# A change to a kernel

A Trainium2 kernel in raw Bass. Each change is traced through the code before it is run; then its result is given, and at the end why.

## The inputs

From the reference program:

~~~python
D_MODEL = 1024
BATCH = 1
SEQ = 512
DEPTH = 1
EXPAND = 2
D_MIX = EXPAND * D_MODEL
HEAD_DIM = 64
D_SSM = D_MIX // 2
D_ATT = D_MIX - D_SSM
H_SSM = D_SSM // HEAD_DIM
H_ATT = D_ATT // HEAD_DIM
SSM_GROUPS = 2
SSM_HPG = H_SSM // SSM_GROUPS
D_STATE = 128
CONV_K = 4
CONV_DIM = D_SSM + 2 * SSM_GROUPS * D_STATE
SSD_CHUNK = 128
DT_MIN = 0.001
DT_MAX = 0.1
ATT_BLOCK = 128
N_EXPERT_GROUPS = 4
EXPERTS_PER_GROUP = 8
N_EXPERTS = N_EXPERT_GROUPS * EXPERTS_PER_GROUP
D_EXPERT = D_MODEL // 4
TOP_K_IN_GROUP = 2
EPS = 1e-6
OFF_Z = 0
OFF_XBC = OFF_Z + D_SSM
OFF_DT = OFF_XBC + CONV_DIM
OFF_Q = OFF_DT + H_SSM
OFF_K = OFF_Q + D_ATT
OFF_V = OFF_K + D_ATT
OFF_F = OFF_V + D_ATT
IN_COLS = OFF_F + H_ATT
kernel_name = "hybrid_ssd_fox_hmoe"
_drawn_inputs = setup_inputs
def setup_inputs(seed: int = 0) -> dict:
    key = jax.random.key(seed)
    ks = jax.random.split(key, 24)
    f32 = jnp.float32
    nrm = lambda k, shp, sc: (jax.random.normal(k, shp, f32) * sc).astype(f32)
    gain = lambda k, shp: 1.0 + 0.05 * jax.random.normal(k, shp, f32)
    dt0 = jnp.exp(jax.random.uniform(ks[5], (DEPTH, H_SSM), f32, np.log(DT_MIN), np.log(DT_MAX)))
    return {
        "x": jax.random.normal(ks[0], (BATCH, SEQ, D_MODEL), f32),
        "norm_mix_w": gain(ks[1], (DEPTH, D_MODEL)),
        "w_in": nrm(ks[2], (DEPTH, D_MODEL, IN_COLS), D_MODEL ** -0.5),
        "conv_w": nrm(ks[3], (DEPTH, CONV_K, CONV_DIM), CONV_K ** -0.5),
        "conv_b": nrm(ks[4], (DEPTH, CONV_DIM), 0.01),
        "dt_bias": dt0 + jnp.log(-jnp.expm1(-dt0)),
        "a_log": jnp.log(jax.random.uniform(ks[6], (DEPTH, H_SSM), f32, 1.0, 16.0)),
        "d_skip": gain(ks[7], (DEPTH, H_SSM)),
        "ssm_norm_w": gain(ks[8], (DEPTH, D_SSM)),
        "q_norm_w": gain(ks[9], (DEPTH, HEAD_DIM)),
        "k_norm_w": gain(ks[10], (DEPTH, HEAD_DIM)),
        "fox_f_bias": 3.0 + 0.5 * jax.random.normal(ks[11], (DEPTH, H_ATT), f32),
        "att_out_norm_w": gain(ks[12], (DEPTH, D_ATT)),
        "w_out": nrm(ks[13], (DEPTH, D_MIX, D_MODEL), D_MIX ** -0.5),
        "norm_ffn_w": gain(ks[14], (DEPTH, D_MODEL)),
        "w_router_group": nrm(ks[15], (DEPTH, D_MODEL, N_EXPERT_GROUPS), D_MODEL ** -0.5),
        "b_router_group": nrm(ks[16], (DEPTH, N_EXPERT_GROUPS), 0.01),
        "w_router_expert": nrm(ks[17], (DEPTH, D_MODEL, N_EXPERTS), D_MODEL ** -0.5),
        "b_router_expert": nrm(ks[18], (DEPTH, N_EXPERTS), 0.01),
        "w_expert_gate": nrm(ks[19], (DEPTH, N_EXPERTS, D_MODEL, D_EXPERT), D_MODEL ** -0.5),
        "w_expert_up": nrm(ks[20], (DEPTH, N_EXPERTS, D_MODEL, D_EXPERT), D_MODEL ** -0.5),
        "w_expert_down": nrm(ks[21], (DEPTH, N_EXPERTS, D_EXPERT, D_MODEL), D_EXPERT ** -0.5),
    }
def setup_inputs(seed=0):
    import zlib
    import numpy as np
    out = dict(_drawn_inputs(seed))
    spreads = {}
    factors = {'conv_b': 4.764, 'b_router_group': 7.827, 'b_router_expert': 6.448}
    for name, (base, spread) in spreads.items():
        noise = np.random.default_rng([zlib.crc32(name.encode()), seed]).standard_normal(out[name].shape)
        drawn = base * np.exp(spread * noise) if base else spread * noise
        out[name] = __import__('jax').numpy.asarray(drawn.astype(out[name].dtype))
    for name, factor in factors.items():
        out[name] = (out[name] * factor).astype(out[name].dtype)
    return out
~~~

## The kernel

This version passes the check below. Parts that the changes do not touch are left out, as marked.

~~~python
from contextlib import ExitStack
import concourse.bass as bass
from concourse import mybir
ALU = mybir.AluOpType
ACT = mybir.ActivationFunctionType
AX = mybir.AxisListType.X
F32 = mybir.dt.float32
F32R = mybir.dt.float32r
BF16 = mybir.dt.bfloat16
I32 = mybir.dt.int32
P = 128
D = 1024
T = 512
TC = T // P
KC = D // P
H = 16
HD = 64
DS = 1024
CONV_K = 4
OFF_Z, OFF_XBC = 0, DS
OFF_DT = OFF_XBC + DS + 512
OFF_Q = OFF_DT + H
OFF_K = OFF_Q + DS
OFF_V = OFF_K + DS
OFF_F = OFF_V + DS
NG, NEG = 4, 8
NE = NG * NEG
DE = 256
EPS = 1e-6
MASKED = -1e30
CAP = 64
NPAIR = NE // 2
ROUNDS = T // CAP
NO_ROW = 4 * T
BLK = 512
RAW = 6
HL = 10
BLOCKS = ([("xbc", 2), ("xbc", 0), ("xbc", 1), ("z", 0), ("z", 1), ("q", 0), ("q", 1), ("k", 0), ("k", 1),
           ("v", 0), ("v", 1), ("so", 0), ("so", 1), ("ao", 0), ("ao", 1)])
NSLOT = len(BLOCKS) * KC
N_XBC, N_Z, N_QK, N_V, N_SO, N_AO, N_END = 0, 12, 20, 36, 44, 52, 60
SSD_OUT = {3: (0, 1, 2), 4: (3, 4, 5), 5: (6, 7)}
FEAT = [8, 9, 10, 11, 0, 1, 2, 3, 4, 5, 6, 7]
TRANSPOSED = [n for n in range(12) if FEAT[n] < 10]
T_X, T_QK, T_SY, T_P, T_AY, T_XN, T_END = 8, 18, 34, 42, 106, 114, 122
NU = TC * H
CV_MIX, CV_SSM, CV_ATT, CV_TAP, CV_CB, CV_Q, CV_K, CV_N = 0, 8, 16, 24, 72, 84, 85, 86
def hybrid_layer(nc, x, norm_mix_w, w_in, conv_w, conv_b, dt_bias, a_log, d_skip, ssm_norm_w, q_norm_w, k_norm_w,
# ... lines 49 to 51 left out
    xn_dram = nc.dram_tensor("xn_rows", [T, D], F32).ap()
    slots_dram = nc.dram_tensor("slots", [T * NE, 4], I32).ap()
    slots_by_pos = slots_dram.rearrange("(s e) w -> s (e w)", e=NE)
    with ExitStack() as ctx:
        uid = [0]
        def sb(name, shape, dt=F32, where=ctx):
            return where.enter_context(nc.sbuf_tensor("s_" + name, shape, dt))
        def overlay(name, kbytes, *groups):
            got = {}
            for group in groups:
                with ExitStack() as inner:
                    for n, shape, dt in group:
                        got[n] = sb(n, shape, dt, inner)
            sb(name, [P, kbytes * 256])
            return got
        sems = {}
        def sem(name):
            if name not in sems:
                sems[name] = ctx.enter_context(nc.semaphore(name))
            return sems[name]
# ... lines 72 to 83 left out
        m.update(overlay("region_s", 51,
                         [("hTl", [P, KC, T], F32R), ("Btm", [P, TC, 256], F32), ("BC", [P, 4, T], F32),
                          ("up", [P, 2, T + 3], F32), ("acc", [P, 2, T], F32), ("xs", [P, 2, T], F32), ("dtfT", [P, T // 2], F32)],
                         [("pad_s", [P, 28 * 256], F32), ("dec", [P, 2, BLK], F32), ("M", [P, 2, BLK], F32), ("Xs", [P, DS], F32),
                          ("Hst", [P, DS], F32), ("y", [P, DS], F32), ("yo", [P, BLK], F32), ("cbs", [P, 256], F32)],
                         [("pad_y", [P, 16 * 256], F32), ("syTh", [P, KC, T], F32R), ("syTl", [P, KC, T], F32R)],
                         [("gu0", [P, 2, 2, KC, DE], F32), ("dn0", [P, 2, 2, D], F32)]))
        m.update(overlay("region_t", 14,
                         [("sq", [P, BLK], F32), ("qn", [P, 2, BLK], F32), ("slot_init", [P, 512], I32),
                          ("wdtf", [P, KC, 32], F32), ("cb3", [P, TC, 96], BF16), ("vecs", [CV_N, P], F32)]
                         + [(n, [P, TC, 32], F32) for n in ("u", "ab", "ew", "w1", "rw", "cor", "res")],
                         [("Pe", [P, 3, T], F32), ("PT", [P, 2, T], F32), ("yTf", [P, 2, T], F32)],
                         [("wffn", [P, D], F32), ("lgT", [P, T // 2], F32), ("wr", [P, KC, NG + NE], F32), ("lg", [P, TC, NG + NE], F32),
                          ("gsel", [P, TC, NG, NEG], F32), ("E12", [P, 2, TC, NE], F32), ("t12", [P, 2, TC, NE], F32)]
# ... lines 98 to 101 left out
                         ))
        m.update(overlay("region_z", 16, [("zs", [P, TC, D], F32)], [("dn3", [P, 2, 2, D], F32)]))
        zs = m["zs"]
        ident, tri, stri, ones = (sb(n, [P, P]) for n in ("ident", "tri", "stri", "ones"))
        ident_b, mask_ssd, mask_att = (sb(n, [P, P], BF16) for n in ("ident_b", "mask_ssd", "mask_att"))
# ... lines 107 to 117 left out
        ssq, rln, rx = (sb(n, [P, 4]) for n in ("ssq", "rln", "rx"))
        yss, yln, rs_s = (sb(n, [P, 4]) for n in ("yss", "yln", "rs_s"))
        ass, aln, rs_a = (sb(n, [P, 4]) for n in ("ass", "aln", "rs_a"))
        fss, fln, rf = (sb(n, [P, 4]) for n in ("fss", "fln", "rf"))
# ... lines 122 to 138 left out
        ps = [ctx.enter_context(nc.psum_tensor(f"bank{i}", [P, 512], F32)) for i in range(8)]
# ... lines 140 to 142 left out
        Btm, BC, up, acc, xs = m["Btm"], m["BC"], m["up"], m["acc"], m["xs"]
        dec, M, Xs, Hst, y, yo, cbs = (m[n] for n in ("dec", "M", "Xs", "Hst", "y", "yo", "cbs"))
        Pe, PT, yTf = m["Pe"], m["PT"], m["yTf"]
        V = X
        wdtf, cb3, vecs, u, ab, ew, w1, rw, cor, res = (
# ... lines 148 to 150 left out
        def heads(ap, n=HD):
            return ap.rearrange("p (h d) -> p h d", d=n)
        def over(ap, *shape):
            return ap.unsqueeze(len(ap.shape)).broadcast_to(list(shape))
        def slot_source(i):
            kind, j = BLOCKS[i // KC]
            k = i % KC
            if kind in ("so", "ao"):
                r = (DS if kind == "ao" else 0) + k * P
                return w_out[r:r + P, j * BLK:(j + 1) * BLK]
            c = {"xbc": OFF_XBC, "z": OFF_Z, "q": OFF_Q, "k": OFF_K, "v": OFF_V}[kind] + j * BLK
            return w_in[k * P:(k + 1) * P, c:c + BLK]
        def pass_read(eng, n):
            if n < N_Z:
                eng.wait_ge(sem("up_copied"), n + 1)
            elif n < N_QK:
                eng.wait_ge(sem("z_silu"), n - N_Z + 1)
            elif n < N_V:
                eng.wait_ge(sem("qk_scaled"), n - N_QK + 1)
            elif n < N_SO:
                eng.wait_ge(sem("v_copied"), n - N_V + 1)
            else:
                eng.wait_ge(sem("residual_added"), n - N_SO + 1)
        def slot_read(eng, i):
            b, k = divmod(i, KC)
            if k < KC - 1:
                eng.wait_ge(sem("slot_used"), b * (KC - 1) + k + 1)
            else:
                eng.wait_ge(sem("pass_done"), 4 * b + 4)
        def low_made(eng, what, i):
            eng.wait_ge(sem(f"{what}_low_{'dve' if i % 2 else 'pool'}"), i // 2 + 1)
        def low_part(eng, what, i, low, full, high):
            eng.wait_ge(sem(what + "_high"), i + 1)
            eng.tensor_tensor(low, full, high.bitcast(F32), ALU.subtract)\
                .then_inc(sem(f"{what}_low_{'dve' if i % 2 else 'pool'}"), 1)
        def weight_low(eng, i):
            low_part(eng, "w", i, wl[:, i % HL, :], raw[:, i % RAW, :], wh[:, i % HL, :])
        def input_low(eng, k):
            low_part(eng, "hT", k, hTl[:, k, :], hTf[:, k, :], hTh[:, k, :])
        def output_low(eng, k, group):
            hi, lo = ((m["syTh"], m["syTl"]), (m["ayTh"], m["ayTl"]))[group]
            low_part(eng, "yT", group * KC + k, lo[:, k, :], yTf[:, k % 2, :], hi[:, k, :])
        def slots_after(n):
            b, j = divmod(n, 4)
            first = b * KC + HL
            took = range(first, first + KC - 1) if j == 2 else range(first + KC - 1, first + KC) if j == 3 else ()
            return [i for i in took if i < NSLOT]
# ... lines 198 to 212 left out
        def xnT_stored(eng, k):
            eng.wait_ge(sem("xnT_stored_act" if k % 2 == 0 else "xnT_stored_dve"), k // 2 + 1)
        def pt_stored(eng, v):
            eng.wait_ge(sem("pt_stored_act" if v % 2 == 0 else "pt_stored_dve"), v // 2 + 1)
        def tbank(i):
            return ps[2 + i % 2]
        def load_weight_slot(sp, i):
            if i >= RAW:
                low_made(sp, "w", i - RAW)
            sp.dma_start(raw[:, i % RAW, :], slot_source(i)).then_inc(sem(f"raw_in{i % RAW}"), 16)
        def gate_up_buffer(p, r4):
            if isinstance(p, int) and p < 3:
                return p, 2
            return (0, p + 1) if r4 % 2 else (1, p)
        def down_buffer(p, r4):
            if isinstance(p, int) and p < 4:
                return p, 2
            return (0, p - 1) if r4 % 2 else (1, p)
        def load_gate_up(sp, p, b, wrap=False, parts=(0, 1, 2, 3)):
            e = p % NPAIR if wrap else p
            for half in range(2):
                for which, w in ((0, w_expert_gate), (1, w_expert_up)):
                    if 2 * half + which not in parts:
                        continue
                    src = w[0][bass.ds(e + half * NPAIR, 1)].rearrange("e (k p) f -> p (e k) f", p=P)
                    sp.dma_start(m[f"gu{b}"][:, half, which, :, :], src).then_inc(sem(f"gu_in{b}"), 16)
        def load_down(sp, p, b, wrap=False):
            e = p % NPAIR if wrap else p
            for half in range(2):
                src = w_expert_down[0][bass.ds(e + half * NPAIR, 1)].rearrange("e (k p) n -> p (e k) n", p=P)
                sp.dma_start(m[f"dn{b}"][:, half, :, :], src).then_inc(sem(f"dn_in{b}"), 16)
        def load_experts(sp, p, b, free, wrap=False):
            sp.wait_ge(sem("gate_up_done"), free)
            load_gate_up(sp, p, b, wrap)
            sp.wait_ge(sem("down_done"), free)
            load_down(sp, p, b, wrap)
        def experts(eng, expert):
            for r in range(4):
                expert(r, r, first=r < 2)
            with eng.Fori(1, NPAIR // 4) as it:
                for r in range(4):
                    expert(it * 4 + r, r)
            eng.wait_ge(sem("most_known"), 1)
            over_cap = eng.value_load(most_i[0:1, 0:1])
            with eng.If(over_cap > CAP):
                with eng.Fori(NPAIR // 4, ROUNDS * NPAIR // 4) as it:
                    for r in range(4):
                        expert(it * 4 + r, r)
        block = ctx.enter_context(nc.Block())
        @block.sync
        def _(sp):
# ... lines 264 to 278 left out
            sp.wait_ge(sem("sy_transposed"), KC)
            sp.wait_ge(sem("y_squared"), TC)
            sp.dma_start(zs[:, :, :], x.rearrange("(c p) d -> p c d", p=P)).then_inc(sem("residual_in"), 16)
            for i in range(N_AO // 4 * KC, NSLOT):
                load_weight_slot(sp, i)
# ... lines 284 to 294 left out
            for c in range(TC):
                sp.wait_ge(sem("residual_added"), 12 + c + 1)
                sp.dma_start(out[c * P:(c + 1) * P, :], zs[:, c, :]).then_inc(sem("out_stored"), 16)
            sp.wait_ge(sem("xn_transposed"), KC)
            sp.wait_ge(sem("xn_out"), 16 * TC)
# ... lines 300 to 327 left out
        def _(pool):
            count = [0]
            def step():
                count[0] += 1
                return count[0]
# ... lines 333 to 381 left out
            def lows(first, end):
                for i in range(first, end, 2):
                    weight_low(pool, i)
            for k in range(0, KC, 2):
                input_low(pool, k)
            def scaled_x(c):
                if c < TC - 1:
                    if c:
                        pool.wait_ge(sem("state_done"), 2 * c)
                    pool.tensor_tensor(heads(Xs[:]), heads(X[:, c, :]), over(dte[:, c, :], P, H, HD), ALU.mult)\
                        .then_inc(sem("x_to_end"), 1)
                if c:
                    pool.wait_ge(sem("gated"), c)
                pool.tensor_tensor(heads(y[:]), heads(X[:, c, :]), over(dskip[:], P, H, HD), ALU.mult)\
                    .then_inc(sem("y_skip"), 1)
            def gate(c):
                pool.wait_ge(sem("y_whole"), 2 * c + 2)
                pool.wait_ge(sem("z_silu"), TC + c + 1)
                pool.tensor_tensor(zs[:, c, :], y[:], zs[:, c, :], ALU.mult).then_inc(sem("gated"), 1)
            lows(0, KC * 5)
            pool.wait_ge(sem("scales_known"), 1)
            pool.wait_ge(sem("x_rows"), 10)
            pool.wait_ge(sem("dskip_in"), 16)
            scaled_x(0)
            lows(KC * 5, KC * 6)
            for c in range(TC - 1):
                gate(c)
                lows(KC * (6 + c), KC * (7 + c))
                scaled_x(c + 1)
            lows(KC * 9, KC * 10)
            gate(TC - 1)
            lows(KC * 10, KC * 10 + HL)
            for k in range(0, KC, 2):
                output_low(pool, k, 0)
            lows(KC * 10 + HL, KC * 13 + HL)
            for k in range(0, KC, 2):
                output_low(pool, k, 1)
            lows(KC * 13 + HL, NSLOT)
            pool.wait_ge(sem("slots_cleared"), 16)
            pool.wait_ge(sem("payload_ready"), 1)
            for k in range(2):
                for c in range(TC):
                    pool.indirect_dma_start(
                        out=slots_dram[:, :], out_offset=bass.IndirectOffsetOnAxis(ap=dest_i[:, k, c:c + 1], axis=0),
                        in_=pay[:, k, c, :], in_offset=None).then_inc(sem("slots_moved"), 16)
            pool.wait_ge(sem("slots_moved"), 16 * (2 * TC))
            pool.wait_ge(sem("xn_out"), 16 * TC)
            def held(n):
                pool.wait_ge(sem("pool_seq"), n + count[0])
                pool.tensor_tensor(spare[0:1, 0:1], ones[0:1, 0:1], ones[0:1, 0:1], ALU.mult).then_inc(sem("pool_seq"), 1)
            def gather(p, r4, n):
                j = r4 % 2
                if r4 >= 2 or not isinstance(p, int):
                    pool.wait_ge(sem("xg_transposed"), p - 1)
                if not isinstance(p, int):
                    pool.wait_ge(sem(f"rows_out{j}"), (p - j) * 8 - 16)
                    pool.wait_ge(sem("y_scaled_act"), p - 3)
                    pool.wait_ge(sem("y_scaled_dve"), p - 3)
                held(n)
                pool.tensor_copy(slot[:, r4, :], slots[:, bass.ds(p, 1), :].rearrange("p a w -> p (a w)"))\
                    .then_inc(sem("pool_seq"), 1)
                held(n + 2)
                pool.indirect_dma_start(out=m["xg"][:, j, :], out_offset=None, in_=xn_dram[:, :],
                                        in_offset=bass.IndirectOffsetOnAxis(ap=slot[:, r4, 0:1], axis=0))\
                    .then_inc(sem(f"xg_in{j}"), 16)
            def gather_more(p, r4, n, row):
                j, e = r4 % 2, p % NPAIR
                pool.wait_ge(sem("xg_transposed"), p - 1)
                pool.wait_ge(sem(f"rows_out{j}"), (p - j) * 8)
                pool.wait_ge(sem("y_scaled_act"), p - 1)
                pool.wait_ge(sem("y_scaled_dve"), p - 1)
                held(n)
                for half in range(2):
                    pool.dma_start(slot[half * CAP:(half + 1) * CAP, r4, :],
                                   slots_by_pos[bass.ds(row, CAP), bass.ds((e + half * NPAIR) * 4, 4)])\
                        .then_inc(sem(f"slot_in{j}"), 16)
                pool.wait_ge(sem(f"slot_in{j}"), (p - j) * 16 - NPAIR * 16 + 32)
                held(n + 1)
                pool.indirect_dma_start(out=m["xg"][:, j, :], out_offset=None, in_=xn_dram[:, :],
                                        in_offset=bass.IndirectOffsetOnAxis(ap=slot[:, r4, 0:1], axis=0))\
                    .then_inc(sem(f"xg_in{j}"), 16)
            def scatter(p, r4, n):
                j = r4 % 2
                if not isinstance(p, int) or p:
                    pool.wait_ge(sem(f"rows_out{1 - j}"), (p + j) * 8)
                pool.wait_ge(sem("y_scaled_act"), p + 1)
                pool.wait_ge(sem("y_scaled_dve"), p + 1)
                held(n)
                pool.indirect_dma_start(out=out[:, :], out_offset=bass.IndirectOffsetOnAxis(ap=slot[:, r4, 1:2], axis=0),
                                        in_=m["yrow"][:, j, :], in_offset=None, bounds_check=T - 1, oob_is_err=False,
                                        compute_op=ALU.add).then_inc(sem(f"rows_out{j}"), 16)
            pool.wait_ge(sem("most_known"), 1)
            for half in range(2):
                pool.dma_start(slots[half * CAP:(half + 1) * CAP, :, :].rearrange("p e w -> p (e w)"),
                               slots_by_pos[0:CAP, half * NPAIR * 4:(half + 1) * NPAIR * 4]).then_inc(sem("slots_moved"), 16)
            pool.wait_ge(sem("slots_moved"), 16 * (2 * TC + 2))
            gather(0, 0, 0)
            gather(1, 1, 3)
            pool.wait_ge(sem("out_stored"), 16 * TC)
            for p in range(2, 4):
                gather(p, p, 4 * p - 2)
                scatter(p - 2, p - 2, 4 * p + 1)
            with pool.Fori(1, NPAIR // 4) as it:
                for r4 in range(4):
                    gather(it * 4 + r4, r4, it * 16 + (4 * r4 - 2))
                    scatter(it * 4 + (r4 - 2), (r4 + 2) % 4, it * 16 + (4 * r4 + 1))
            for p in range(NPAIR - 2, NPAIR):
                scatter(p, p % 4, 3 * NPAIR + p)
            pool.wait_ge(sem("most_known"), 1)
            over_cap = pool.value_load(most_i[0:1, 0:1])
            with pool.If(over_cap > CAP):
                with pool.Fori(NPAIR // 4, ROUNDS * NPAIR // 4) as it:
                    for r4 in (0, 2):
                        for j in range(2):
                            gather_more(it * 4 + (r4 + j), r4 + j, it * 12 + (NPAIR + 3 * r4 + 2 * j), (it // (NPAIR // 4)) * CAP)
                        for j in range(2):
                            scatter(it * 4 + (r4 + j), r4 + j, it * 12 + (NPAIR + 3 * r4 + 4 + j))
                for j in range(2):
                    pool.wait_ge(sem(f"rows_out{j}"), 16 * (ROUNDS * NPAIR // 2))
        @block.scalar
        def _(act):
            def rstd(total, ln, r, name, scale, width):
                act.activation(ln, total, ACT.Ln, bias=eps[:], scale=1.0 / width).then_inc(sem(name + "_ln"), 1)
                act.wait_ge(sem(name + "_ln"), scale)
                act.activation(r, ln, ACT.Exp, scale=-0.5).then_inc(sem(name + "_rstd"), 1)
            act.preload_act_table_set("natural_log_exp_and_others")
            act.wait_ge(sem("eps_set"), 1)
            for c in range(TC):
                act.wait_ge(sem(f"x_in{c}"), 16)
                if c:
                    act.wait_ge(sem("x_squared"), c)
                act.activation(hTf[:, 0:2, :].rearrange("p k t -> p (k t)"), xin[:, c, :], ACT.Square, accum_out=ssq[:, c:c + 1])\
                    .then_inc(sem("x_squared"), 1)
            act.wait_ge(sem("x_squared"), TC)
            rstd(ssq[:], rln[:], rx[:], "x", 1, D)
            act.dma_start(brow[:, 0:H], dt_bias[0].partition_broadcast(P)).then_inc(sem("brow_in"), 16)
            act.dma_start(brow[:, H:], fox_f_bias[0].partition_broadcast(P)).then_inc(sem("brow_in"), 16)
            act.dma_start(alog[:], a_log[0].partition_broadcast(P)).then_inc(sem("alog_in"), 16)
            act.dma_start(dskip[:], d_skip[0].partition_broadcast(P)).then_inc(sem("dskip_in"), 16)
            act.dma_start(rbias[:, 0:NG], b_router_group[0].partition_broadcast(P)).then_inc(sem("rbias_in"), 16)
            act.dma_start(rbias[:, NG:], b_router_expert[0].partition_broadcast(P)).then_inc(sem("rbias_in"), 16)
            for k in range(KC):
                act.wait_ge(sem("hT_scaled"), k + 1)
                act.activation(hTh[:, k, :], hTf[:, k, :], ACT.Copy).then_inc(sem("hT_high"), 1)
            def high(i):
                act.wait_ge(sem(f"raw_in{i % RAW}"), 16 * (i // RAW + 1))
                if i >= HL:
                    slot_read(act, i - HL)
                act.activation(wh[:, i % HL, :], raw[:, i % RAW, :], ACT.Copy).then_inc(sem("w_high"), 1)
            for i in range(HL):
                high(i)
            act.wait_ge(sem("dt_abs"), 1)
            act.activation(ew[:], ab[:], ACT.Exp, scale=-1.0).then_inc(sem("dt_exp"), 1)
            act.wait_ge(sem("alog_in"), 16)
            act.activation(ea[:], alog[:], ACT.Exp).then_inc(sem("a_exp"), 1)
            act.wait_ge(sem("dt_one_plus"), 1)
            act.activation(ab[:], w1[:], ACT.Ln).then_inc(sem("dt_ln"), 1)
            def highs_after(n):
                for i in slots_after(n):
                    high(i)
            def silu_x(n):
                act.wait_ge(sem("conv_done"), n + 1)
                f = FEAT[n]
                if f < 8:
                    if n >= 6:
                        act.wait_ge(sem("x_transposed"), n - 2 - 1)
                    dst = xs[:, n % 2, :]
                else:
                    dst = BC[:, f - 8, :]
                act.activation(dst, acc[:, n % 2, :], ACT.Silu).then_inc(sem("x_silu"), 1)
            for n in range(N_XBC, N_Z):
                act.wait_ge(sem("pass_done"), n + 1)
                if n >= 2:
                    act.wait_ge(sem("conv_done"), n - 1)
                act.activation(up[:, n % 2, 3:], ps[n % 2][:], ACT.Copy).then_inc(sem("up_copied"), 1)
                if n:
                    silu_x(n - 1)
                highs_after(n)
            silu_x(N_Z - 1)
            act.wait_ge(sem("ends_known"), 1)
            act.activation(ecum[:], cum[:, :, 0:H], ACT.Exp).then_inc(sem("decays_exp"), 1)
            act.activation(dte[:], res[:, :, 0:H], ACT.Exp).then_inc(sem("decays_exp"), 1)
            act.activation(etot[:], tot[:, :, 0:H], ACT.Exp).then_inc(sem("decays_exp"), 1)
            for n in range(N_Z, N_QK):
                i = n - N_Z
                act.wait_ge(sem("pass_done"), n + 1)
                act.activation(zs[:, n % 4, (i // 4) * BLK:(i // 4 + 1) * BLK], ps[n % 2][:], ACT.Silu)\
                    .then_inc(sem("z_silu"), 1)
                highs_after(n)
            def qk_square(i):
                act.wait_ge(sem("pass_done"), N_QK + i + 1)
                if i:
                    act.wait_ge(sem("qk_sum"), i)
                act.activation(m["sq"][:], ps[i % 2][:], ACT.Square).then_inc(sem("qk_squared"), 1)
            def qk_rstd(i):
                act.wait_ge(sem("qk_sum"), i + 1)
                rstd(qss[:, i, :], qss[:, i, :], qr[:, i, :], "qk", i + 1, HD)
            def qk_store(i):
                act.wait_ge(sem("qk_transposed"), i + 1)
                b, c = (i // 4) % 2, i % 4
                dst = (qT if i < 8 else kT)[:, 4 * b:4 * b + 4, c * P:(c + 1) * P]
                src = tbank(T_QK + i)[:].rearrange("p (r t) -> p r t", r=4)
                act.activation(dst, src, ACT.Copy, scale=qkw[:] if i < 8 else 1.0).then_inc(sem("qkT_stored"), 1)
            def decays(c, w):
                act.wait_ge(sem("seg_done"), 4 * c + w + 1)
                if 4 * c + w >= 2:
                    act.wait_ge(sem("m_done"), 4 * c + w - 1)
                for h in range(4 * w, 4 * w + 4):
                    q = (h % 4) * P
                    last = act.activation(dec[:, w % 2, q:q + P], ps[5 + w % 2][:, q:q + P], ACT.Exp, bias=ncum[:, c, h:h + 1])
                last.then_inc(sem("decay_exp"), 1)
            def cb_copy(c):
                act.wait_ge(sem("cb_done"), c + 1)
                if c:
                    act.wait_ge(sem("m_done"), 4 * c)
                act.activation(cbs[:], ps[4][:, 0:256], ACT.Copy).then_inc(sem("cb_copied"), 1)
            def y_square(c):
                act.wait_ge(sem("gated"), c + 1)
                act.activation(Xs[:], zs[:, c, :], ACT.Square, accum_out=yss[:, c:c + 1]).then_inc(sem("y_squared"), 1)
                act.wait_ge(sem("y_squared"), c + 1)
            for i in range(16):
                n = N_QK + i
                qk_square(i)
                qk_rstd(i)
                if i:
                    qk_store(i - 1)
                if i % 4 == 0:
                    cb_copy(i // 4)
                    decays(i // 4, 0)
                    decays(i // 4, 1)
                if i % 4 == 1:
                    decays(i // 4, 2)
                    decays(i // 4, 3)
                highs_after(n)
            qk_store(15)
            def y_high(k, group):
                act.wait_ge(sem("yT_scaled"), group * KC + k + 1)
                if k == 0:
                    act.wait_ge(sem("gated"), TC)
                    if group:
                        act.wait_ge(sem("pass_done"), N_AO)
                hi = (m["syTh"], m["ayTh"])[group]
                act.activation(hi[:, k, :], yTf[:, k % 2, :], ACT.Copy).then_inc(sem("yT_high"), 1)
            for i in range(8):
                n = N_V + i
                act.wait_ge(sem("pass_done"), n + 1)
                if i == 0:
                    act.wait_ge(sem("diag_done"), 4 * TC)
                    act.wait_ge(sem("y_skip"), TC)
                act.activation(V[:, i % 4, (i // 4) * BLK:(i // 4 + 1) * BLK], ps[n % 2][:], ACT.Copy).then_inc(sem("v_copied"), 1)
                highs_after(n)
                if i == 2:
                    for c in range(TC):
                        y_square(c)
                    rstd(yss[:], yln[:], rs_s[:], "y", 1, DS)
                for k in SSD_OUT.get(i, ()):
                    y_high(k, 0)
            for n in range(N_SO, N_AO):
                act.wait_ge(sem("pass_done"), n + 1)
                highs_after(n)
            def p_exp(v):
                n = P * (v // H + 1)
                act.wait_ge(sem("max_known"), v + 1)
                if v >= 3:
                    act.wait_ge(sem("p_transposed"), v - 2)
                act.activation(Pe[:, v % 3, 0:n], ps[4 + v % 3][:, 0:n], ACT.Exp, bias=nmax[:, v:v + 1],
                               accum_out=rsum[:, v:v + 1]).then_inc(sem("p_exp"), 1)
            def pt_store(v):
                n = P * (v // H + 1)
                act.wait_ge(sem("p_transposed"), v + 1)
                if v >= 2:
                    act.wait_ge(sem("pv_done"), v - 1)
                act.activation(PT[:, v % 2, 0:n], tbank(T_P + v)[:, 0:n], ACT.Copy).then_inc(sem("pt_stored_act"), 1)
            act.wait_ge(sem("slots_cleared"), 16)
            for v in range(NU + 1):
                if v < NU:
                    p_exp(v)
                if v >= 1 and (v - 1) % 2 == 0:
                    pt_store(v - 1)
            act.preload_act_table_set("natural_log")
            for c in range(TC):
                act.wait_ge(sem("ya_stored"), 2 * c + 2)
                if c:
                    act.wait_ge(sem("ya_squared"), c)
                else:
                    act.wait_ge(sem("p_transposed"), NU)
                act.activation(Pe[:, 0:2, :].rearrange("p a t -> p (a t)"), ya[:, c, :], ACT.Square, accum_out=ass[:, c:c + 1]).then_inc(sem("ya_squared"), 1)
            act.wait_ge(sem("ya_squared"), TC)
            rstd(ass[:], aln[:], rs_a[:], "ya", 1, DS)
            for k in range(KC):
                if k == 0:
                    act.wait_ge(sem("s_done"), NU)
                y_high(k, 1)
            for n in range(N_AO, N_AO + 4):
                act.wait_ge(sem("pass_done"), n + 1)
                highs_after(n)
            act.preload_act_table_set("natural_log")
            act.dma_start(m["wffn"][:], norm_ffn_w[0].partition_broadcast(P)).then_inc(sem("wffn_in"), 16)
            act.dma_start(wr[:, :, 0:NG], w_router_group[0].rearrange("(k p) g -> p k g", p=P)).then_inc(sem("wr_in"), 16)
            act.dma_start(wr[:, :, NG:], w_router_expert[0].rearrange("(k p) g -> p k g", p=P)).then_inc(sem("wr_in"), 16)
            for c in range(TC):
                act.wait_ge(sem("residual_added"), 12 + c + 1)
                if c:
                    act.wait_ge(sem("f_squared"), c)
                act.activation(m["xnT"][:, 0:2, :].rearrange("p k t -> p (k t)"), zs[:, c, :], ACT.Square, accum_out=fss[:, c:c + 1]).then_inc(sem("f_squared"), 1)
            act.wait_ge(sem("f_squared"), TC)
            rstd(fss[:], fln[:], rf[:], "f", 1, D)
            for c in range(TC):
                act.wait_ge(sem("xn_scaled"), c + 1)
                act.dma_start(xn_dram[c * P:(c + 1) * P, :], xn[:, c, :]).then_inc(sem("xn_out"), 16)
            for k in range(0, KC, 2):
                act.wait_ge(sem("xn_transposed"), k + 1)
                act.activation(m["xnT"][:, k, :], tbank(T_XN + k)[:], ACT.Copy).then_inc(sem("xnT_stored_act"), 1)
            act.wait_ge(sem("router_done"), 1)
            act.activation(lgT[HD:HD + NG + NE, :], ps[4][HD:HD + NG + NE, 0:T // 2], ACT.Copy).then_inc(sem("logits_copied"), 1)
            act.wait_ge(sem("group_shifted"), 1)
            act.activation(gex[:], gex[:], ACT.Exp).then_inc(sem("group_exp"), 1)
            act.wait_ge(sem("pair_diff"), 1)
            act.activation(e2, e2, ACT.Exp).then_inc(sem("pair_exp"), 1)
            def expert(p, r4, first=False):
                j = r4 % 2
                act.wait_ge(sem("xg_transposed"), p + 1)
                if not first:
                    act.wait_ge(sem("gate_up_done"), p - 1)
                act.activation(m["xgT"][:, j, 0:4, :].rearrange("p k t -> p (k t)"), ps[2][:], ACT.Copy).then_inc(sem("xgT_act"), 1)
                act.wait_ge(sem("gate_up_done"), p + 1)
                if not first or j:
                    act.wait_ge(sem("hid_done"), p)
                act.activation(m["sg"][:], ps[j][:, 0:DE], ACT.Silu).then_inc(sem("gate_silu"), 1)
                act.wait_ge(sem("down_done"), p + 1)
                if not first:
                    act.wait_ge(sem(f"rows_out{j}"), (p - j) * 8)
                act.activation(m["yrow"][:, j, 0:BLK], ps[6][:], ACT.Copy, scale=slot[:, r4, 2:3].bitcast(F32))\
                    .then_inc(sem("y_scaled_act"), 1)
            experts(act, expert)
        @block.tensor
        def _(pe):
            pe.wait_ge(sem("const_ident"), 1)
            pe.wait_ge(sem("vec_in"), 16 * 9)
            pe.transpose(ps[7][:, 0:CV_N], vecs[:], ident[0:CV_N, 0:CV_N]).then_inc(sem("cvec_done"), 1)
            for k in range(KC):
                if k >= 2:
                    t_read(pe, k - 2)
                for c in range(TC):
                    pe.wait_ge(sem("x_scaled"), c + 1)
                    last = pe.transpose(tbank(k)[:, c * P:(c + 1) * P], xin[:, c, k * P:(k + 1) * P], ident[:])
                last.then_inc(sem("hT_done"), 1)
            pe.wait_ge(sem("wdtf_in"), 16 * 2)
            for k in range(KC):
                pe.wait_ge(sem("hT_scaled"), k + 1)
                for half in range(2):
                    last = pe.matmul(ps[5][half * HD:half * HD + 32, 0:T // 2], wdtf[:, k, :],
                                     hTf[:, k, half * T // 2:(half + 1) * T // 2], start=(k == 0), stop=(k == KC - 1))
            last.then_inc(sem("dtf_done"), 1)
            def three(dst, ah, al, bh, bl, start, stop):
                pe.matmul(dst, ah, bh, start=start, stop=False)
                pe.matmul(dst, ah, bl, start=False, stop=False)
                return pe.matmul(dst, al, bh, start=False, stop=stop)
            def one_pass(n):
                b, j = divmod(n, 4)
                kind = BLOCKS[b][0]
                if n >= 2 and n not in (N_AO, N_AO + 1):
                    pass_read(pe, n - 2)
                if n in (N_AO, N_AO + 1):
                    pe.wait_ge(sem("ya_stored"), 6 + n - N_AO + 1)
                hi, lo = {"ao": (m["ayTh"], m["ayTl"]), "so": (m["syTh"], m["syTl"])}.get(kind, (hTh, hTl))
                for k in range(KC):
                    i = b * KC + k
                    if j == 0:
                        low_made(pe, "w", i)
                        if kind == "so":
                            low_made(pe, "yT", k)
                        elif kind == "ao":
                            low_made(pe, "yT", KC + k)
                        elif n == 0:
                            low_made(pe, "hT", k)
                    s = i % HL
                    if kind == "xbc":
                        f = slice(j * P, (j + 1) * P)
                        last = three(ps[n % 2][:], wh[:, s, f], wl[:, s, f], hTh[:, k, :], hTl[:, k, :], k == 0, k == KC - 1)
                    else:
                        t = slice(j * P, (j + 1) * P)
                        last = three(ps[n % 2][:], hi[:, k, t], lo[:, k, t], wh[:, s, :], wl[:, s, :], k == 0, k == KC - 1)
                    if j == 3 and k < KC - 1:
                        last.then_inc(sem("slot_used"), 1)
                last.then_inc(sem("pass_done"), 1)
            def x_transpose(q):
                n = TRANSPOSED[q]
                f = FEAT[n]
                pe.wait_ge(sem("x_silu"), n + 1)
                t_read(pe, T_X + q - 2)
                src = xs[:, n % 2, :] if f < 8 else BC[:, f - 8, :]
                for c in range(TC):
                    last = pe.transpose(tbank(T_X + q)[:, c * P:(c + 1) * P], src[:, c * P:(c + 1) * P], ident[:])
                last.then_inc(sem("x_transposed"), 1)
            def small_sums():
                pe.wait_ge(sem("dtf_copied"), 2)
                for c in range(TC):
                    at = slice(c // 2 * HD, c // 2 * HD + 32)
                    last = pe.transpose(ps[6 + c // 2][:, c % 2 * 32:(c % 2 + 1) * 32], m["dtfT"][at, c % 2 * P:(c % 2 + 1) * P],
                                        ident[at, at])
                last.then_inc(sem("dtf_rows"), 1)
            def small_cums():
                pe.wait_ge(sem("logs_known"), 1)
                pe.wait_ge(sem("const_tri"), 2)
                pe.wait_ge(sem("const_ones"), 1)
                flat = lf[:].rearrange("p c h -> p (c h)")
                pe.matmul(ps[7][:, 0:P], tri[:], flat, start=True, stop=True)
                pe.matmul(ps[7][:, P:2 * P], ones[:], flat, start=True, stop=True).then_inc(sem("cums_done"), 1)
            def small_rows():
                pe.wait_ge(sem("parts_known"), 1)
                pe.wait_ge(sem("const_masks"), 1)
                for c in range(TC):
                    last = pe.transpose(ps[5][0:96, :].bitcast(BF16)[:, c * P:(c + 1) * P], cb3[:, c, :], ident_b[:])
                last.then_inc(sem("crow_done"), 1)
            tr = 0
            for n in range(N_QK):
                one_pass(n)
                if n == 0:
                    small_sums()
                if n == 1:
                    small_cums()
                if n == 2:
                    small_rows()
                while tr < 10 and TRANSPOSED[tr] <= n - 2:
                    x_transpose(tr)
                    tr += 1
            def seg(c, w):
                v = 4 * c + w
                if v >= 2:
                    pe.wait_ge(sem("decay_exp"), v - 1)
                for h in range(4 * w, 4 * w + 4):
                    dst = ps[5 + w % 2][:, (h % 4) * P:(h % 4 + 1) * P]
                    pe.matmul(dst, hsel[:, h:h + 1].broadcast_to([96, P]), crow[:, c * P:(c + 1) * P], start=True, stop=False)
                    last = pe.matmul(dst, ident_b[:], mask_ssd[:], start=False, stop=True)
                last.then_inc(sem("seg_done"), 1)
            def diag(c, w):
                pe.wait_ge(sem("m_done"), 4 * c + w + 1)
                g = w // 2
                if w % 2 == 0:
                    if g:
                        pe.wait_ge(sem("y_diag"), 2 * c + 1)
                    elif c:
                        pe.wait_ge(sem("state_kept"), 2 * c)
                for h in range(4 * w, 4 * w + 4):
                    at = (h % 8) * HD
                    n = P if h % 8 < 7 else HD
                    last = pe.matmul(ps[7][:, at:at + n], M[:, w % 2, (h % 4) * P:(h % 4 + 1) * P], X[:, c, h * HD:h * HD + n],
                                     start=True, stop=True)
                last.then_inc(sem("diag_done"), 1)
            def cb(c):
                if c:
                    pe.wait_ge(sem("state_kept"), 2 * c - 1)
                for g in range(2):
                    last = pe.matmul(ps[4][:, g * P:(g + 1) * P], BC[:, g, c * P:(c + 1) * P], BC[:, 2 + g, c * P:(c + 1) * P],
                                     start=True, stop=True)
                last.then_inc(sem("cb_done"), 1)
            def y_off(c, g):
                if g == 0:
                    pe.wait_ge(sem("cb_copied"), c + 1)
                else:
                    pe.wait_ge(sem("y_off_scaled"), 2 * (c - 1) + 1)
                pe.wait_ge(sem("state_kept"), 2 * (c - 1) + g + 1)
                pe.matmul(ps[4][:], BC[:, 2 + g, c * P:(c + 1) * P], Hst[:, g * BLK:(g + 1) * BLK], start=True, stop=True)\
                    .then_inc(sem("y_off_done"), 1)
            def state(c, g):
                pe.wait_ge(sem("x_to_end"), c + 1)
                if g == 0:
                    if c:
                        pe.wait_ge(sem("y_off_scaled"), 2 * c)
                    else:
                        pe.wait_ge(sem("cb_copied"), 1)
                else:
                    pe.wait_ge(sem("y_diag"), 2 * c + 2)
                pe.matmul(ps[4 if g == 0 else 7][:], Btm[:, c, g * P:(g + 1) * P], Xs[:, g * BLK:(g + 1) * BLK],
                          start=True, stop=True).then_inc(sem("state_done"), 1)
            def qk_transpose(i):
                pe.wait_ge(sem("qk_scaled"), i + 1)
                t_read(pe, T_QK + i - 2)
                for r in range(4):
                    last = pe.transpose(tbank(T_QK + i)[:, r * P:(r + 1) * P], m["qn"][:, i % 2, r * P:(r + 1) * P], ident[:])
                last.then_inc(sem("qk_transposed"), 1)
# ... lines 864 to 896 left out
            def y_transpose(k, group):
                i = (T_SY, T_AY)[group] + k
                t_read(pe, i - 2)
                src = (zs, ya)[group]
                for c in range(TC):
                    if group == 0:
                        pe.wait_ge(sem("gated"), c + 1)
                    last = pe.transpose(tbank(i)[:, c * P:(c + 1) * P], src[:, c, k * P:(k + 1) * P], ident[:])
                last.then_inc(sem("sy_transposed" if group == 0 else "ay_transposed"), 1)
            for n in range(N_V + 1, N_SO):
                one_pass(n)
                for k in SSD_OUT.get(n - N_V, ()):
                    y_transpose(k, 0)
            for n in range(N_SO, N_AO):
                one_pass(n)
            def scores(v):
                qb, h = divmod(v, H)
                n = P * (qb + 1)
                if v >= 3:
                    pe.wait_ge(sem("p_exp"), v - 2)
                r = slice((h % 2) * HD, (h % 2 + 1) * HD)
                s = ps[4 + v % 3]
                pe.matmul(s[:, 0:n], qT[r, h // 2, qb * P:(qb + 1) * P], kT[r, h // 2, 0:n], start=True, stop=False)
                pe.matmul(s[:, 0:n], hsel[:, H + h:H + h + 1].broadcast_to([96, P]), crow[:, 0:n], start=False, stop=True)
                pe.matmul(s[:, qb * P:n], ident_b[:], mask_att[:], start=False, stop=True, skip_group_check=True)\
                    .then_inc(sem("s_done"), 1)
            def p_transpose(v):
                pe.wait_ge(sem("p_exp"), v + 1)
                t_read(pe, T_P + v - 2)
                for kb in range(v // H + 1):
                    last = pe.transpose(tbank(T_P + v)[:, kb * P:(kb + 1) * P], Pe[:, v % 3, kb * P:(kb + 1) * P], ident[:])
                last.then_inc(sem("p_transposed"), 1)
            def pv(v):
# ... lines 930 to 957 left out
            def router(k):
                xnT_stored(pe, k)
                for half in range(2):
                    last = pe.matmul(ps[4][half * HD:half * HD + NG + NE, 0:T // 2], wr[:, k, :],
                                     m["xnT"][:, k, half * T // 2:(half + 1) * T // 2], start=(k == 0), stop=(k == KC - 1))
                return last
# ... lines 964 to 1033 left out
        def _(dve):
            count = [0]
            def step():
                count[0] += 1
                return count[0]
# ... lines 1039 to 1123 left out
            def lows_after(n):
                for i in slots_after(n):
                    if i % 2:
                        weight_low(dve, i)
            def crow_copy():
                dve.wait_ge(sem("crow_done"), 1)
                dve.tensor_copy(crow[:], ps[5][0:96, :].bitcast(BF16)[:, 0:T]).then_inc(sem("crow_copied"), 1)
# ... lines 1131 to 1146 left out
            def x_rows(q):
                dve.wait_ge(sem("x_transposed"), q + 1)
                f = FEAT[TRANSPOSED[q]]
                dst = X[:, :, f * P:(f + 1) * P] if f < 8 else Btm[:, :, (f - 8) * P:(f - 7) * P]
                dve.tensor_copy(dst, tbank(T_X + q)[:].rearrange("p (c t) -> p c t", c=TC)).then_inc(sem("x_rows"), 1)
# ... lines 1152 to 1165 left out
            def qk_sum(i):
                dve.wait_ge(sem("qk_squared"), i + 1)
                dve.tensor_reduce(qss[:, i, :], heads(m["sq"][:]), AX, ALU.add).then_inc(sem("qk_sum"), 1)
            def qk_scale(i):
                dve.wait_ge(sem("qk_rstd"), i + 1)
                if i >= 2:
                    dve.wait_ge(sem("qk_transposed"), i - 1)
                dve.tensor_tensor(heads(m["qn"][:, i % 2, :]), heads(ps[i % 2][:]), over(qr[:, i, :], P, 8, HD), ALU.mult)\
                    .then_inc(sem("qk_scaled"), 1)
            def m_product(c, w):
                v = 4 * c + w
                dve.wait_ge(sem("decay_exp"), v + 1)
                dve.wait_ge(sem("cb_copied"), c + 1)
                if v >= 2:
                    dve.wait_ge(sem("diag_done"), v - 1)
                g = w // 2
                for h in range(4 * w, 4 * w + 4):
                    q = slice((h % 4) * P, (h % 4 + 1) * P)
                    last = dve.scalar_tensor_tensor(out=M[:, w % 2, q], in0=dec[:, w % 2, q], scalar=sp[:, c, h:h + 1],
                                                    in1=cbs[:, g * P:(g + 1) * P], op0=ALU.mult, op1=ALU.mult)
                last.then_inc(sem("m_done"), 1)
# ... lines 1187 to 1231 left out
            def yT_scale(k, group):
                dve.wait_ge(sem("sy_transposed" if group == 0 else "ay_transposed"), k + 1)
                if k >= 2:
                    low_made(dve, "yT", group * KC + k - 2)
                col = (CV_SSM, CV_ATT)[group] + k
                dve.tensor_scalar(yTf[:, k % 2, :], tbank((T_SY, T_AY)[group] + k)[:], cvec[:, col:col + 1], None, ALU.mult)\
                    .then_inc(sem("yT_scaled"), 1)
            for n in range(N_V, N_SO):
                lows_after(n)
                for k in SSD_OUT.get(n - N_V, ()):
                    yT_scale(k, 0)
                    if k % 2 == 0 and k:
# ... lines 1244 to 1246 left out
            def add_residual(i):
                n = N_SO + i
                dve.wait_ge(sem("pass_done"), n + 1)
                r = rs_s if i < 8 else rs_a
                dst = zs[:, i % 4, (i // 4 % 2) * BLK:(i // 4 % 2 + 1) * BLK]
                dve.scalar_tensor_tensor(out=dst, in0=ps[n % 2][:], scalar=r[:, i % 4:i % 4 + 1], in1=dst, op0=ALU.mult, op1=ALU.add)\
                    .then_inc(sem("residual_added"), 1)
                lows_after(n)
# ... lines 1255 to 1258 left out
            def row_max(v):
                n = P * (v // H + 1)
                dve.wait_ge(sem("s_done"), v + 1)
                dve.tensor_reduce(nmax[:, v:v + 1], ps[4 + v % 3][:, 0:n], AX, ALU.max, negate=True).then_inc(sem("max_known"), 1)
            def pt_store(v):
                n = P * (v // H + 1)
                dve.wait_ge(sem("p_transposed"), v + 1)
                if v >= 2:
                    dve.wait_ge(sem("pv_done"), v - 1)
                dve.tensor_copy(PT[:, v % 2, 0:n], tbank(T_P + v)[:, 0:n]).then_inc(sem("pt_stored_dve"), 1)
            def ya_store(w):
                qb, g = divmod(w, 2)
                dve.wait_ge(sem("pv_done"), 8 * w + 8)
                dve.reciprocal(rinv[:, 8 * w:8 * w + 8], rsum[:, 8 * w:8 * w + 8]).then_inc(sem("dve_seq"), 1)
                dve.wait_ge(sem("dve_seq"), step())
                if w == 0:
                    dve.wait_ge(sem("pass_done"), N_AO)
                dve.tensor_tensor(heads(ya[:, qb, g * BLK:(g + 1) * BLK]), heads(ps[w % 2][:]), over(rinv[:, 8 * w:8 * w + 8], P, 8, HD),
                                  ALU.mult).then_inc(sem("ya_stored"), 1)
# ... lines 1278 to 1296 left out
            for c in range(TC):
                dve.scalar_tensor_tensor(out=xn[:, c, :], in0=zs[:, c, :], scalar=rf[:, c:c + 1], in1=m["wffn"][:], op0=ALU.mult,
                                         op1=ALU.mult).then_inc(sem("xn_scaled"), 1)
            for k in range(1, KC, 2):
# ... lines 1301 to 1311 left out
            def first_max(vals, top, at, tmp, n):
                dve.tensor_reduce(top, vals, AX, ALU.max).then_inc(sem("dve_seq"), 1)
                dve.wait_ge(sem("dve_seq"), step())
                dve.tensor_tensor(tmp, vals, over(top, P, TC, n), ALU.is_lt).then_inc(sem("dve_seq"), 1)
                dve.wait_ge(sem("dve_seq"), step())
                dve.scalar_tensor_tensor(out=tmp, in0=tmp, scalar=float(NE), in1=iota[:, 0:n].unsqueeze(1).broadcast_to([P, TC, n]),
                                         op0=ALU.mult, op1=ALU.add).then_inc(sem("dve_seq"), 1)
                dve.wait_ge(sem("dve_seq"), step())
                dve.tensor_reduce(at, tmp, AX, ALU.min).then_inc(sem("dve_seq"), 1)
                dve.wait_ge(sem("dve_seq"), step())
            def one_hot(dst, at, n):
                dve.tensor_tensor(dst, iota[:, 0:n].unsqueeze(1).broadcast_to([P, TC, n]), over(at, P, TC, n), ALU.is_equal)\
                    .then_inc(sem("dve_seq"), 1)
                dve.wait_ge(sem("dve_seq"), step())
# ... lines 1326 to 1400 left out
_INS = ["x", "norm_mix_w", "w_in", "conv_w", "conv_b", "dt_bias", "a_log", "d_skip", "ssm_norm_w", "q_norm_w", "k_norm_w",
        "fox_f_bias", "att_out_norm_w", "w_out", "norm_ffn_w", "w_router_group", "b_router_group", "w_router_expert",
        "b_router_expert", "w_expert_gate", "w_expert_up", "w_expert_down"]
def kernel(**inputs):
# ... lines 1405 to 1410 left out
    for name in _INS:
        a = _np.ascontiguousarray(inputs[name])
        arrays[f"in_{name}_dram"] = a
        args.append(nc.dram_tensor(f"in_{name}_dram", a.shape, _mybir.dt.from_np(a.dtype), kind="ExternalInput").ap())
    args.append(nc.dram_tensor("out_0_dram", (1, T, D), _mybir.dt.float32, kind="ExternalOutput").ap())
# ... lines 1416 to 1419 left out
~~~

## The check

Each version is built for the chip and then run in the instruction-level simulator with its race detector on. The run must end, and the outputs must be finite and agree with the reference within bounds. A version can fail by a data race, a semaphore race, a deadlock, NaN or inf, wrong values, a read of memory that it has not written, or a refusal by the build. The simulator fills memory that was never written with NaN and refuses most reads of bytes that still belong to an earlier tile. The race detector takes semaphore waits and drains, with what follows from them, as order. Queue order serves between TensorE's matmuls and transposes, except in the row-tile case below; on another engine it does not order a compute instruction's write after an earlier compute instruction's read, whatever the distance. It also counts as data races, when nothing orders them, two engines on one PSUM bank and 32-partition quadrant, reads included; two matmuls from different row tiles of one tiling mode into one bank and quadrant; and two Pool instructions in which different Q7 cores both read or both write the same 16 partitions, the cores being counted from each operand's start partition. A wait on an engine's compute instruction covers its earlier compute instructions. Most reads of SBUF or PSUM bytes last written under another tensor's name are refused, padding included.

## Change 1, to the kernel above

~~~diff
--- before.py
+++ after.py
@@ -597,7 +597,7 @@
                 act.activation(cbs[:], ps[4][:, 0:256], ACT.Copy).then_inc(sem("cb_copied"), 1)
             def y_square(c):
                 act.wait_ge(sem("gated"), c + 1)
-                act.activation(Xs[:], zs[:, c, :], ACT.Square, accum_out=yss[:, c:c + 1]).then_inc(sem("y_squared"), 1)
+                act.activation(Pe[:, 0:2, :].rearrange("p a t -> p (a t)"), zs[:, c, :], ACT.Square, accum_out=yss[:, c:c + 1]).then_inc(sem("y_squared"), 1)
                 act.wait_ge(sem("y_squared"), c + 1)
             for i in range(16):
                 n = N_QK + i
@@ -630,12 +630,12 @@
                     act.wait_ge(sem("y_skip"), TC)
                 act.activation(V[:, i % 4, (i // 4) * BLK:(i // 4 + 1) * BLK], ps[n % 2][:], ACT.Copy).then_inc(sem("v_copied"), 1)
                 highs_after(n)
-                if i == 2:
+                for k in SSD_OUT.get(i, ()):
+                    y_high(k, 0)
+                if i == 5:
                     for c in range(TC):
                         y_square(c)
                     rstd(yss[:], yln[:], rs_s[:], "y", 1, DS)
-                for k in SSD_OUT.get(i, ()):
-                    y_high(k, 0)
             for n in range(N_SO, N_AO):
                 act.wait_ge(sem("pass_done"), n + 1)
                 highs_after(n)
~~~

### Trace

1. The diff, in order.
 - Hunk 1: `y_square` sends its discarded squares to `Pe[:, 0:2, :]` instead of `Xs[:]`. The input `zs[:, c, :]`, the accumulator column `yss[:, c:c + 1]` and the semaphore `y_squared` stay.
 - Hunk 2: the four `y_square` calls and the `"y"` `rstd` move from V pass i == 2 to i == 5. There they come after `y_high(6, 0)` and `y_high(7, 0)`.

2. Shape and engine. `Pe` is `[P, 3, T]` F32, so `Pe[:, 0:2, :]` flattens to [128, 1024], equal to `zs[:, c, :]`. ScalarE may write SBUF. `ya_squared` later uses the same expression. The operand is legal and adds no space.

3. Which bytes are written? In region_t, `Pe` starts at 0, so the write covers 0..4 KiB. The first group puts `sq` at 0..2 KiB and `qn` at 2..6 KiB, so the write hits `sq` and `qn[:, 0, :]`. `slot_init` is at 6..8 KiB, and the later `yTf` is at 10..14 KiB. Neither is hit, so the late `slots_cleared` wait is not needed here, and `y_high` reads of `yTf` are untouched.

4. Is `sq` still being read? Its last write is `qk_square(15)` on ScalarE and its last read is `qk_sum(15)` on VectorE. `qk_rstd(15)` waits `qk_sum` >= 16 on ScalarE before the V loop. Both are finished.

5. Is `qn[:, 0, :]` still live? Its last writer is `qk_scale(14)`. PE reads it in `qk_transpose(14)` after `qk_scaled` >= 15. ScalarE runs `qk_store(15)` with `qk_transposed` >= 16, which covers transposes 14 and 15. That wait precedes the V loop, so both the write and the read are ordered before the new write.

6. The other side: who touches `Pe` next? `p_exp(0)` writes `Pe[:, 0, 0:128]` on the same engine. Each square is followed by `act.wait_ge(sem("y_squared"), c + 1)`: c=0 waits 1, c=1 waits 2, c=3 waits 4. These order square against square and the last square against `p_exp`. `p_transpose(v)` reads only columns 0:n that `p_exp(v)` has just written, so no stale squares are read. The third group's `wffn` is written far later. The group lines left out (98 to 101) cannot be placed; nothing printed shows one of them live in the V phase.

7. What did the old `Xs` write protect? In region_s, `pad_s` 28 KiB, `dec` 4 and `M` 4 put `Xs` at 36..40 KiB. `syTl` spans 32..48 KiB, 2 KiB per k, so k = 2, 3 lie on `Xs`. Had the squares stayed in `Xs` at i == 5, they would have damaged `syTl`; hunk 1 removes that write.
 Is the `syTl` write ordered after PE's last `Xs` read, `state(2, 1)`? `output_low` waits `yT_high`. `y_high(0, 0)` waits `gated` >= 4. `gate(3)` on Pool waits `y_whole` >= 8, and the chunk 3 `y_off` waits `state_kept`, which follows `state_done`. `state_keep` and `y_add` are left out, but the `gated` chain does not pass through `y_squared`. Pool's last `Xs` write, `scaled_x(3 - 1)`, precedes `state(2, *)` through `x_to_end`.

8. Is `zs` still intact at i == 5? `gate(c)` is its last writer before the residual. The residual DMA on sp waits `sy_transposed` >= 8 and `y_squared` >= 4, so it cannot start before the fourth square completes. `add_residual` comes after that DMA's data.

9. Does the delay close a cycle?
 - sp holds back only slots 104 and up (`N_AO // 4 * KC` = 104) behind `y_squared`. Highs after n = 42 and 43 are slots 90 to 97.
 - At i=5, n=41, `slots_after(41)` has j=1 and is empty. ScalarE issues `v_copied` 6 first, then `y_high(6)` and `y_high(7)`.
 - These wait `yT_scaled` 7 and 8. VectorE waits `sy_transposed` 7 and 8, which PE issues after `one_pass(41)`. That pass needs `v_copied` 4, already given. `yT_scale(7)` needs the low part of k=5, whose high part was made at i=4.
 - The squares need `gated` 4, already met at `y_high(0)`. Nothing waits back on them.
 - PE pass 42 needs `v_copied` 5 and pass 43 needs 6, both before the squares.

10. Does a consumer of `rs_s` come too early? `add_residual(0)` runs at n = 44 on VectorE. The wait on `y_rstd` is in unseen lines; printed code shows no use of `rs_s` within the V phase. The increment still comes once, in the same series. `y_ln` still reaches 1 before the Exp.

11. Weighing. The riskiest new access is the write on `qn[:, 0, :]` and `sq`, closed by `qk_store(15)`'s wait `qk_transposed` >= 16 and `qk_rstd(15)`'s wait on `qk_sum`. The `syTl` over `Xs` order stands on `gated`, and no cycle forms. The forecast is a pass; what remains is a hidden wait on `y_rstd` placed inside the V loop.

Verdict before the run: it passes the check (chance of passing: 91 in 100).

### Result

The version passed the check.

## Why change 1 passed

A near version read memory that it had not written, or went out of bounds:

~~~text
RuntimeError: Attempt to read data for sbuf tensor s_syTl (id: 46) accessed memory that's potentially conflicting with
  - s_Xs (line 58, 
~~~

From that version to this one:

~~~diff
--- before.py
+++ after.py
@@ -598,5 +598,5 @@
             def y_square(c):
                 act.wait_ge(sem("gated"), c + 1)
-                act.activation(Xs[:], zs[:, c, :], ACT.Square, accum_out=yss[:, c:c + 1]).then_inc(sem("y_squared"), 1)
+                act.activation(Pe[:, 0:2, :].rearrange("p a t -> p (a t)"), zs[:, c, :], ACT.Square, accum_out=yss[:, c:c + 1]).then_inc(sem("y_squared"), 1)
                 act.wait_ge(sem("y_squared"), c + 1)
             for i in range(16):
~~~

The easiest break is the discarded squares landing on live data. `Xs` spans 36 to 40 KiB of region_s. `syTl` starts after 16 KiB of `pad_y` and 16 KiB of `syTh`, so `syTl[:, 2:4, :]` has the same bytes. At `i == 5` the squares come after `y_high(2, 0)` and `y_high(3, 0)`, whose low parts Pool and VectorE write there for the "so" passes.

The near version had this late order but still wrote `Xs[:]`. Its message refuses a read of `s_syTl` that conflicts with `s_Xs`, and the only line that differs is the destination. The read is likely a PE matmul on `lo[:, k, t]`; the message does not name it. The rule is the checker's, as stated: most reads of bytes last written under another tensor's name are refused.

The new destination, `Pe[:, 0:2, :]`, covers 0 to 4 KiB of region_t: `sq` and `qn[:, 0, :]`. `qk_rstd(15)` waits for `qk_sum` 16, the last read of `sq`. `qk_store(15)` waits for `qk_transposed` 16, after PE's last read of `qn`. Both precede the V loop. `yTf`, at 10 to 14 KiB, is clear. The passing kernel could use `Xs` because its squares ran at `i == 2`, before `y_high(0, 0)` at `i == 3`.

On a chip. No chip run of this version is shown, and a pass in the simulator leaves that open.

The trace in hindsight. The forecast was right. Step 7 decided it: it placed `Xs` on `syTl` k = 2, 3 and said squares kept there at `i == 5` would damage `syTl`, which the near version's message bears out. Steps 4 and 5 close the new place. Recounted: slots 90 to 97, `v_copied` 4, 5 and 6, and `gated` 4 all hold. 

Step 7 rested in part on `state_keep` and `y_add`, step 6 on group lines left out, and step 10 on an unseen `y_rstd` wait. The pass settles, for the checker, that no such wait inside the V loop closes a cycle and that no hidden tensor of region_t was damaged.

To carry over. When an instruction with a throwaway output is moved later, check whether its scratch buffer's bytes have by then passed to an overlaid tensor, and find the waits that end the last reads of the new scratch place.
